# A change to a kernel

A Trainium2 kernel in raw Bass. Each change is traced through the code before it is run; then its result is given, and at the end why.

## The inputs

From the reference program:

~~~python
D_MODEL = 1024
BATCH = 1
SEQ = 1024
DEPTH = 1
DEC_BATCH = 8
DEC_SEQ = 8
PAST_LEN = 1024
PAGE_SIZE = 128
HG_HEADS = 4
HG_DK = 128
HG_DV = 128
HG_KW = HG_HEADS * HG_DK
HG_WIDTH = HG_HEADS * HG_DV
HG_CHUNK = 32
FOX_HEADS = 8
FOX_DH = 64
FOX_WIDTH = FOX_HEADS * FOX_DH
Q_BLOCK = 128
D_FF = 4 * D_MODEL
N_BRANCH = 2
N_MOD = 6
RMS_EPS = 1e-6
SPLIT_SIZES = (HG_KW, HG_KW, HG_WIDTH, HG_WIDTH, FOX_WIDTH, FOX_WIDTH, FOX_WIDTH, FOX_HEADS, N_BRANCH * D_MODEL)
IN_COLS = sum(SPLIT_SIZES)
SPLIT_IDX = [int(i) for i in np.cumsum(SPLIT_SIZES)[:-1]]
kernel_name = "hybrid_hgrn2_fox_adaln_step"
_drawn_inputs = setup_inputs
def setup_inputs(seed: int = 0) -> dict:
    key = jax.random.key(seed)
    ks = jax.random.split(key, 32)
    f32 = jnp.float32
    def nrm(k, shape, scale):
        return jax.random.normal(k, shape, f32) * scale
    n_pages = PAST_LEN // PAGE_SIZE
    n_used = DEC_BATCH * n_pages
    n_phys = n_used + max(1, n_used // 4)
    page_table = jax.random.permutation(ks[0], n_phys)[:n_used].reshape(DEC_BATCH, n_pages).astype(jnp.int32)
    return {
        'x_prompt': nrm(ks[1], (BATCH, SEQ, D_MODEL), 1.0),
        'x_sample': nrm(ks[2], (DEC_BATCH, DEC_SEQ, D_MODEL), 1.0),
        'c_prompt': nrm(ks[3], (BATCH, D_MODEL), 1.0),
        'c_sample': nrm(ks[4], (DEC_BATCH, D_MODEL), 1.0),
        'cache_k': nrm(ks[5], (DEPTH, n_phys, PAGE_SIZE, FOX_HEADS, FOX_DH), 1.0),
        'cache_v': nrm(ks[6], (DEPTH, n_phys, PAGE_SIZE, FOX_HEADS, FOX_DH), 1.0),
        'cache_logf': jax.nn.log_sigmoid(2.0 + nrm(ks[7], (DEPTH, n_phys, PAGE_SIZE, FOX_HEADS), 1.0)),
        'state_hgrn': nrm(ks[8], (DEPTH, DEC_BATCH, HG_HEADS, HG_DK, HG_DV), 0.5),
        'page_table': page_table,
        'ada_w': nrm(ks[9], (DEPTH, D_MODEL, N_MOD * D_MODEL), 0.5 * D_MODEL ** -0.5),
        'ada_b': nrm(ks[10], (DEPTH, N_MOD * D_MODEL), 0.02),
        'norm_mix_pre': 1.0 + nrm(ks[11], (DEPTH, D_MODEL), 0.02),
        'norm_mix_post': 1.0 + nrm(ks[12], (DEPTH, D_MODEL), 0.02),
        'norm_mlp_pre': 1.0 + nrm(ks[13], (DEPTH, D_MODEL), 0.02),
        'norm_mlp_post': 1.0 + nrm(ks[14], (DEPTH, D_MODEL), 0.02),
        'w_in': nrm(ks[15], (DEPTH, D_MODEL, IN_COLS), D_MODEL ** -0.5),
        'hgrn_lower_bounds': nrm(ks[16], (DEPTH + 1, HG_KW), 0.1),
        'hgrn_onorm': 1.0 + nrm(ks[17], (DEPTH, HG_DV), 0.02),
        'fox_b_f': 2.0 + nrm(ks[18], (DEPTH, FOX_HEADS), 0.1),
        'w_br_h': nrm(ks[19], (DEPTH, HG_WIDTH, D_MODEL), HG_WIDTH ** -0.5),
        'w_br_f': nrm(ks[20], (DEPTH, FOX_WIDTH, D_MODEL), FOX_WIDTH ** -0.5),
        'w_out': nrm(ks[21], (DEPTH, D_MODEL, D_MODEL), D_MODEL ** -0.5),
        'w_mlp_up': nrm(ks[22], (DEPTH, D_MODEL, D_FF), D_MODEL ** -0.5),
        'w_mlp_down': nrm(ks[23], (DEPTH, D_FF, D_MODEL), D_FF ** -0.5),
    }
def setup_inputs(seed=0):
    import zlib
    import numpy as np
    out = dict(_drawn_inputs(seed))
    spreads = {}
    factors = {'norm_mix_pre': 2.936,
     'norm_mix_post': 62.491,
     'norm_mlp_pre': 80.337,
     'norm_mlp_post': 113.319,
     'hgrn_onorm': 23.368,
     'cache_v': 2.953,
     'cache_logf': 64.0,
     'cache_k': 3.017}
    for name, (base, spread) in spreads.items():
        noise = np.random.default_rng([zlib.crc32(name.encode()), seed]).standard_normal(out[name].shape)
        drawn = base * np.exp(spread * noise) if base else spread * noise
        out[name] = __import__('jax').numpy.asarray(drawn.astype(out[name].dtype))
    for name, factor in factors.items():
        out[name] = (out[name] * factor).astype(out[name].dtype)
    return out
~~~

## The kernel

This version passes the check below. Parts that the changes do not touch are left out, as marked.

~~~python
from contextlib import ExitStack
import concourse.bass as bass
from concourse import mybir
F32 = mybir.dt.float32
F32R = mybir.dt.float32r
BF16 = mybir.dt.bfloat16
I32 = mybir.dt.int32
ALU = mybir.AluOpType
ACT = mybir.ActivationFunctionType
AX = mybir.AxisListType.X
P = 128
NEG = -1e30
EPS = 1e-6
HG_CHUNK = 32
def build_layer(nc, x_prompt, x_sample, c_prompt, c_sample, cache_k, cache_v, cache_logf, state_hgrn, page_table,
# ... lines 16 to 19 left out
    _, L, D = x_prompt.shape
    NB, LS, _ = x_sample.shape
    TS = NB * LS
# ... lines 23 to 25 left out
    _, NPHYS, PAGE, FH, DH = cache_k.shape
    NPG = page_table.shape[1]
    PAST = NPG * PAGE
    HH, DK, DV = state_hgrn.shape[2:]
    HW, FW = HH * DK, FH * DH
# ... lines 31 to 33 left out
    G = FW // P
# ... lines 35 to 38 left out
    HS = TS // 4
# ... lines 40 to 52 left out
    U_OUT = U_MG + 2 * KD
# ... lines 54 to 67 left out
    cv_v = cache_v[0].rearrange("g p h d -> g p (h d)")
# ... lines 69 to 72 left out
    with ExitStack() as ctx:
# ... lines 74 to 77 left out
        def laid_over(name, at, n, dt=F32):
# ... lines 79 to 98 left out
        new_neg_room = sb("new_neg", [P, NB * (TS + LS)], BF16)
        new_neg = new_neg_room[:, 0:NB * TS].rearrange("p (b k) -> p b k", k=TS)
        new_neg_own = new_neg_room[:, :].rearrange("p (b k) -> p b k", k=TS + LS)[:, :, 0:LS]
        not_after = sb("not_after", [LS, P // LS, LS])
# ... lines 103 to 105 left out
        d_past = reset[0:TS, 0:PAST + LS]
# ... lines 107 to 116 left out
        half = sb("half", [P, NT + 1])
# ... lines 118 to 121 left out
        pages = sb("pages", [1, NB * NPG], I32)
# ... lines 123 to 128 left out
        work = sb("work", [P, WORK])
        def cut_r(at, n, rows=P):
# ... lines 131 to 169 left out
        scores_ready, max_ready, probs_ready, rinv_ready, probs_tr, pt_copied, pt_low, pv_done, o_copied = map(
            sem, ("scores_ready", "max_ready", "probs_ready", "rinv_ready", "probs_tr", "pt_copied", "pt_low", "pv_done",
                  "o_copied"))
        pick_set, r_spread, r_copied = map(sem, ("pick_set", "r_spread", "r_copied"))
        sk_landed, sv_landed = [sem("sk_landed0"), sem("sk_landed1")], [sem("sv_landed0"), sem("sv_landed1")]
# ... lines 175 to 208 left out
        def phase_end(eng, me, k, wait=True):
# ... lines 210 to 215 left out
        def split_hi(act, n, slot, landed, slot_free=False, home=None):
            act.wait_ge(raw_landed[slot], landed)
# ... lines 218 to 258 left out
        past_lf = reset[:, 0:NPG * NB * FH].rearrange("p (g b h) -> p g b h", b=NB, h=FH)
# ... lines 260 to 273 left out
        d_two, pick = u_lo[:, 0, 0:PAST + LS], u_lo[:, 1, 0:P]
        sK, sKT, sV = cut(0, NPG, FW), cut(4096, G, PAST), cut(8192, NPG, FW)
        sP = cut(12288, PAST + TS)
        sPT = cut(13376, NPG + 1, P)
# ... lines 278 to 298 left out
        q_by_b_room = cut(ring + 3392, NB * (TS + LS))
        q_by_b = q_by_b_room[:, 0:NB * TS].rearrange("p (b t) -> p b t", t=TS)
        q_by_b_own = q_by_b_room.rearrange("p (b t) -> p b t", t=TS + LS)[:, :, 0:LS]
# ... lines 302 to 313 left out
        ORDER = [0, 1, 2, 3, NT, 4, 5, 6, 7]
# ... lines 315 to 321 left out
        def token_cols(s):
            return slice(P * ORDER[s], P * ORDER[s] + token_rows(s))
# ... lines 324 to 408 left out
            return 16 * g + 4 * b + p
        STEPS = [4 if kind == "U" else 7 for kind, g, b, p in JOBS]
        FIRST = [sum(STEPS[0:q]) for q in range(NQ + 1)]
        PRODUCTS = [(q, i) for q in range(NQ) for i in range(STEPS[q])]
        DOWN_NO = [sum(kind == "D" for kind, g, b, p in JOBS[0:q]) for q in range(NQ + 1)]
        EVICTED = [(q, i) for q in range(NQ) for i in range(4 if JOBS[q][0] == "U" else 7)]
        FIRST_BANK = FIRST
        def block_end(e):
            return FIRST[JOBS.index(("D", e // 16, e // 4 % 4, 3)) + 1]
        def finished_in(q):
            if q and JOBS[q - 1][0] == "U" and q - 1 != LAST_UP and JOBS[q][0] == "U":
                return JOBS[q - 1]
            if q > 4 and JOBS[q - 1][0] == "D" and JOBS[q][0] == "U":
                return JOBS[q - 5]
            return None
        LAST_UP = max(q for q in range(NQ) if JOBS[q][0] == "U")
        def act_evictions(q):
            return 4 * (q - DOWN_NO[q]) + DOWN_NO[q]
        def job_bank(m):
            return bank((4, 5, 2, 3, 0, 1)[m % 6], 0, H)
        def weight_of(n):
            q, i = PRODUCTS[n]
            raw = mw_raw[q % 2]
            if JOBS[q][0] == "U":
                return raw[:, i // 2, 4 * (i % 2):4 * (i % 2) + 4, :]
            return (raw[:, 0, 0:4, :], w_sum[0], w_sum[1], raw[:, 0, 4:8, :], w_sum[2], w_sum[3], raw[:, 1, 4:8, :])[i]
        A_DONE = JOBS.index(("D", 0, NHB - 1, 3)) + 1
        FIN_AT = [FIRST[A_DONE] + 2 * f for f in range(NF)]
        LAST_BANKS = [(4, 5, 2, 3, 0, 1)[(FIRST[NQ] - 1 - back) % 6] for back in range(6)]
        LATE = sorted((0, 2, 4), key=lambda at: -min(LAST_BANKS.index(at), LAST_BANKS.index(at + 1)))
        FIN_BANK = [[6, 6, 6, 6, 6], [6, LATE[0], LATE[1], LATE[2], 6]]
        fin_tok = [[words(at, 1024, rows=P if f < 4 else 2 * HS)
                    for f, at in enumerate((U_AT[2], 23680, 23680 + 4 * H, 26632, 51688))],
                   [words(U_AT[0] + 1024 * f, 1024, rows=P if f < 4 else 2 * HS) for f in range(NF)]]
        post2_p = [words(U_AT[3], 1024), words(17408, 1024)]
        post2_s = [words(U_AT[3] + 1024, 1024, rows=2 * HS), words(18432, 1024, rows=2 * HS)]
        x1_last = words(27752, 1024)
        y_samples = words(52712, KD, 2, HS)
        def fin_tile_at(g, f):
            return f if g == 0 else (2, 3, 0, 1, 4)[f]
        def fin_rows(f):
            return P if f < 4 else 2 * HS
        def fin_psum(g, f):
            at = 512 * FIN_BANK[g][f]
            return psum[0:fin_rows(f), at:at + 1024]
        def pt_column(e, kb):
            low = (e // 2 + 1) // 2
            return 2048 + P * kb if kb < low else 2560 + P * (kb - low)
        def score_span(a, gg):
            n = P * (a // 2 + 1)
# ... lines 459 to 464 stand in the diff
            return v[:, d, 1:NC].unsqueeze(2).broadcast_to([P, NB, LS])
        block = ctx.enter_context(nc.Block())
        @block.sync
        def _(sp):
            sp.dma_start(c_rows[0:KD, :], c_prompt[0].rearrange("(k p) -> k p", p=P)).then_inc(c_landed, 16)
            sp.dma_start(c_rows[KD:NC * KD, :], c_sample.rearrange("b (k p) -> (b k) p", p=P)).then_inc(c_landed, 16)
            for t in range(0, NT, 2):
                sp.dma_start(xall[:, t, :], xp_v[:, t, :]).then_inc(x_landed[t // 2], 16)
            sp.sem_inc(raw_landed[0], 16)
            def load_ada(k):
                sp.dma_start(ada_ring[k % 6], ada_v[:, k, 0:2048]).then_inc(ada_landed[k % 6], 16)
            def load(n, slot, src, width=P):
                if not (isinstance(n, int) and n < 2):
                    sp.wait_ge(w_lo_ready, n - 1)
                    if not isinstance(n, int):
                        past_waits(sp, "sp")
                sp.dma_start(w_raw[:, slot, :].rearrange("p (k n) -> p k n", n=width), src)\
                    .then_inc(raw_landed[slot], 16)
            for k in range(KD):
                if k >= 6:
                    sp.wait_ge(ada_used, k - 5)
                load_ada(k)
            load(U_FOX, U_FOX % 2, w_in_v[:, :, O_FK:O_FK + P])
            for g in range(G):
                for j, off in enumerate((O_FK, O_FQ, O_FV)):
                    if g or j:
                        n, slot, _ = number(U_FOX, 0, 0, 3 * g + j)
                        load(n, slot, w_in_v[:, :, off + P * g:off + P * g + P])
            def load_heads(first, last):
                for i in range(first, last):
# ... lines 495 to 502 stand in the diff
            def page_numbers(b):
                return [sp.value_load(pages[0:1, bass.ds(b * NPG + g, 1)], min_val=0, max_val=NPHYS - 1)
                        for g in range(NPG)]
            load_heads(0, 2)
            sp.wait_ge(pages_landed, 16)
            page = page_numbers(0)
            sp.wait_ge(qk_split, G)
            sp.wait_ge(new_stashed, G)
            sp.wait_ge(tok_copied, 6 * G)
            for t in range(6):
                load_page(page, sK, ck_v, sk_landed, t)
            sp.dma_start(k_sample[0].rearrange("b l h d -> (b l) (h d)"), k_new_tok[:, :]).then_inc(rows_stored, 16)
            sp.dma_start(v_sample[0].rearrange("b l h d -> (b l) (h d)"), v_new[:, :]).then_inc(rows_stored, 16)
            sp.wait_ge(lf_out_copied, 1)
            sp.dma_start(logf_prompt[0, 0].rearrange("(t p) h -> p t h", p=P),
                         lf_out[:, 0:NT * FH].rearrange("p (t h) -> p t h", h=FH)).then_inc(rows_stored, 16)
            sp.dma_start(logf_sample[0].rearrange("b l h -> (b l) h"), lf_out[0:TS, NT * FH:NT * FH + FH])\
                .then_inc(rows_stored, 16)
            sp.wait_ge(pv_done, NT * G)
            sp.wait_ge(kv_stored, 32 * G)
            for t in range(6, NPG):
                load_page(page, sK, ck_v, sk_landed, t)
            page = page_numbers(1)
            for e in order:
                sp.wait_ge(done_of[e], 2)
            for part in range(2):
                sp.wait_ge(sk_tr, 4 * part + 4)
                load_pages(page, sK, ck_v, sk_landed, part)
            with sp.Fori(1, NB - 1) as b:
                page = page_numbers(b + 1)
                for part in range(2):
                    sp.wait_ge(sk_tr, 8 * b + (4 * part + 4))
                    past_waits(sp, "sp")
                    load_pages(page, sK, ck_v, sk_landed, part)
            load_heads(2, 4 * HH)
            with sp.Fori(0, KD // 2) as it:
                for dd in range(2):
                    for j in range(2):
                        n, slot, _ = number(U_MG, 4, it, 2 * dd + j)
                        load(n, slot, w_in_v[:, :, bass.ds((2 * it + dd) * P + (O_MG + j * D), P)])
            def load_out(k):
                load(U_OUT + k, (U_OUT + k) % 2, w_out_v[:, OUT_ORDER[k]:OUT_ORDER[k] + 1, :], width=1024)
            def load_x(s):
                src = xs_v if ORDER[s] == NT else xp_v[:, ORDER[s], :]
                sp.dma_start(x_tok[s % 3][0:token_rows(s), :], src).then_inc(x_landed[s % 3], 16)
            def load_rows(v, row_p, row_s, landed):
                sp.dma_start(row_p.rearrange("p (d x) -> p d x", x=P),
                             rows_of[0, v].unsqueeze(0).broadcast_to([P, KD, P])).then_inc(landed, 16)
                for b in range(NB):
                    sp.dma_start(row_s[LS * b:LS * b + LS, :].rearrange("p (d x) -> p d x", x=P),
                                 rows_of[1 + b, v].unsqueeze(0).broadcast_to([LS, KD, P])).then_inc(landed, 16)
            load_out(0)
            load_out(1)
            sp.wait_ge(unit_done, U_OUT)
            for i in range(2):
                sp.wait_ge(merged_stored[i], 16 * (KD - 2) // 2)
            for d in range(KD - 2):
                if d >= 3:
                    sp.wait_ge(x_landed[d % 3], 32 + 16)
                sp.dma_start(merged_home(d), merged_dram[d].rearrange("p (j c) -> p j c", c=2 * P))\
                    .then_inc(x_landed[d % 3], 16)
            for k in range(2, 4):
                load_out(k)
            for e in order:
                sp.wait_ge(done_of[e], 5)
            for s in range(3):
                load_x(s)
            load_out(4)
            sp.wait_ge(rows_stored, 64 + 16)
            for v in range(3):
                load_rows(v, rows_p[v], rows_s[v], rows_landed)
                load_out(5 + v)
            def load_weights(q):
                kind, g, b, p = JOBS[q]
                if q >= 2:
                    sp.wait_ge(mw_lo, FIRST[q - 1])
                for half in (1, 0):
                    if kind == "U":
                        at = P * (8 * b + 4 * half + p)
                        src = w_up_v[:, :, at:at + P]
                    else:
                        at = P * (4 * half + p)
                        src = w_dn_v[:, 8 * b:8 * b + 8, at:at + P]
                    sp.dma_start(mw_raw[q % 2][:, half, :, :], src).then_inc(mw_landed[q % 2], 16)
            def load_post2(g):
                sp.dma_start(post2_p[g].rearrange("p (d x) -> p d x", x=P),
                             rows_of[0, 3].unsqueeze(0).broadcast_to([P, KD, P])).then_inc(rows_landed, 16)
                for i in range(NB // 2):
                    sp.dma_start(post2_s[g][LS * i:LS * i + LS, :].rearrange("p (d x) -> p d x", x=P),
                                 rows_of[1 + 4 * g + i, 3].unsqueeze(0).broadcast_to([LS, KD, P]))\
# ... lines 593 to 625 left out
        def _(pool):
# ... lines 627 to 640 left out
            pool.memset(half[:, :], -0.5)
# ... lines 642 to 654 left out
            chunks_only(chunk_mask_s[:, :], TS, LS)
            keep(batch_mask[:, :], 0, [[-LS, NB]], 1, 0.0)
            pool.drain()
            keep(batch_mask[:, :], LS - 1, [[LS, NB]], -1, 0.0)
            for part in range(4):
                pool.affine_select(out=pick_cols[:, :], in_=pick_cols[:, :], compare_op=ALU.not_equal, fill=-1.0,
                                   base=-32 * part, pattern=[[-1, FH + 2]], channel_multiplier=1)
                pool.drain()
            for b in range(NB):
                pool.affine_select(out=neg_pick_s[:, :].rearrange("p (g j q) -> p g j q", j=4, q=LS),
                                   in_=neg_pick_s[:, :].rearrange("p (g j q) -> p g j q", j=4, q=LS),
                                   compare_op=ALU.not_equal, fill=-1.0, base=-FH * b,
                                   pattern=[[-2, G], [-1, 4], [0, LS]], channel_multiplier=1)
                pool.drain()
            keep(not_after[:, :, :], 0, [[0, P // LS], [1, LS]], -1, 0.0)
# ... lines 670 to 672 left out
            for first, last, step in ((0, 4, 2), (4, NT + 1, 5)):
                pool.wait_ge(x_norm, step)
                nc.gpsimd.tensor_tensor(stat[:, first:last], stat[:, first:last], half[:, first:last], ALU.pow)\
                    .then_inc(x_norm, 1)
            pool.wait_ge(hs_step, 3)
            nc.gpsimd.tensor_sub(h_lo[:, :, L:T], junk[:, 0:KD * TS].rearrange("p (d t) -> p d t", t=TS),
                                 h_hi[:, :, L:T].bitcast(F32)).then_inc(hs_step, 1)
            phase_end(pool, "pool", 1)
            pool.memset(scan_ones, 1.0).then_inc(pool_zeroed, 1)
            for head in range(2):
                other = slice(64 * (1 - head), 64 * (1 - head) + 64)
                pool.memset(k_bias[head][other, :].bitcast(F32), 0.0)
            pool.drain().then_inc(pool_zeroed, 1)
            pool.wait_ge(pages_landed, 16)
            pool.wait_ge(lf_ready, 1)
            for b in range(NB):
                pool.dma_start(d_past[FH * b:FH * b + FH, PAST:PAST + LS], lf_T[:, L + LS * b:L + LS * b + LS])\
                    .then_inc(lf_new_moved, 16)
            def pick_heads(g):
                for head in range(2):
                    other = slice(64 * (1 - head), 64 * (1 - head) + 64)
                    pool.tensor_copy(q_pick[head][other, :],
                                     pick_cols[other, bass.ds(2 * g + head, 1)].broadcast_to([64, L]))
                pool.drain().then_inc(pick_set, 1)
            pool.wait_ge(lf_ready, 2)
            pick_heads(0)
            with pool.Fori(0, G // 2) as it:
                for gg in range(2):
                    g = 2 * it + gg
                    pool.wait_ge(acc_read, 6 * it + (U_FOX + 3 * gg + 3))
                    pool.tensor_copy(q_new[:, bass.ds(g, 1), :].rearrange("p a b -> p (a b)"), fqT[:, L:T])
                    pool.tensor_copy(k_new[:, bass.ds(g, 1), :].rearrange("p a b -> p (a b)"), fkT[:, L:T])
                    pool.drain().then_inc(new_stashed, 1)
                    pool.wait_ge(tok_copied, 6 * g + 6)
                    pool.dma_start(kp_v[:, :, bass.ds(g * P, P)], f_ktok).then_inc(kv_stored, 16)
                    pool.dma_start(vp_v[:, :, bass.ds(g * P, P)], f_vtok).then_inc(kv_stored, 16)
                    for i in range(NB // G):
                        b = (NB // G) * g + i
                        for j in range(NPG):
                            page = pool.value_load(pages[0:1, bass.ds(b * NPG + j, 1)], min_val=0, max_val=NPHYS - 1)
                            pool.dma_start(past_lf[:, j, bass.ds(b, 1), :].rearrange("p a h -> p (a h)"),
                                           cl_v[bass.ds(page, 1), :, :].rearrange("a p h -> p (a h)"))\
                                .then_inc(past_logf_landed, 16)
                    pool.wait_ge(scores_ready, 16 * g + 16)
                    past_waits(pool, "pool")
                    pick_heads(g + 1)
            pool.wait_ge(kv_stored, 32 * G)
            phase_end(pool, "pool", 2)
            pool.memset(sQ, 0.0).then_inc(pool_zeroed, 1)
            def value_pages(b, after=None):
                page = [pool.value_load(pages[0:1, bass.ds(b * NPG + t, 1)], min_val=0, max_val=NPHYS - 1)
                        for t in range(NPG)]
                for t in range(NPG):
# ... lines 726 to 733 stand in the diff
            phase_end(pool, "pool", 3)
            pool.memset(q_by_b_room, 0.0)
            pool.memset(reset[:, :], 1.0)
            pool.drain()
            pool.memset(reset[:, 0:L:HG_CHUNK], 0.0)
            pool.memset(reset[:, L:T:LS], 0.0)
            pool.memset(h_ms, 1.0)
            pool.memset(to_end, 1.0)
            pool.memset(a_mask[0], 0.0)
            pool.memset(a_mask[1], 0.0)
            pool.memset(a_mask_s, 0.0)
            pool.drain().then_inc(pool_zeroed, 1)
            pool.sem_inc(states_free, 1)
            with pool.Fori(0, HH) as h:
                pool.dma_start(s_states, state_hgrn[0, :, bass.ds(h, 1), :, :].rearrange("b a k v -> k b (a v)"))\
                    .then_inc(s0_landed, 16)
                pool.wait_ge(eb_ready, 2 * h + 2)
                past_waits(pool, "pool")
                pool.tensor_copy(to_end[:, :, 2:3], decay_of(3))
                pool.drain()
                for c in (1, 0):
                    nc.gpsimd.tensor_tensor(to_end[:, :, c:c + 1], to_end[:, :, c + 1:c + 2], decay_of(c + 1), ALU.mult)
                    pool.drain()
                nc.gpsimd.tensor_tensor(tile_decay.unsqueeze(2), to_end[:, :, 0:1], decay_of(0), ALU.mult)
                pool.drain().then_inc(hg_prep, 1)
                pool.wait_ge(hg_ops, 3 * h + 1)
                past_waits(pool, "pool")
                pool.tensor_copy(q_from1[:, :, 0:HG_CHUNK], in_tiles(hQ[:, 0:L], 2, 3))
                pool.tensor_copy(q_from0[:, :, 0:HG_CHUNK], in_tiles(hQ[:, 0:L], 1, 2))
                pool.drain().then_inc(hg_prep, 1)
                pool.wait_ge(hms_ready, h + 1)
                nc.gpsimd.tensor_tensor(h_ms, h_ms, half[:, :], ALU.pow).then_inc(hrstd, 1)
                pool.wait_ge(s_ready, NT * h + NT)
                past_waits(pool, "pool")
                pool.dma_start(s_prompt[0, 0, bass.ds(h, 1), :, :].rearrange("a k v -> k (a v)"), states[NT % 4])\
                    .then_inc(state_stored, 16)
                pool.wait_ge(s_new_ready, h + 1)
                past_waits(pool, "pool")
                pool.dma_start(s_sample[0, :, bass.ds(h, 1), :, :].rearrange("b a k v -> k b (a v)"), s_states)\
                    .then_inc(state_stored, 16)
                pool.wait_ge(state_stored, 32 * h + 32)
                pool.sem_inc(states_free, 1)
            phase_end(pool, "pool", 4)
            def load_br(d):
                pool.dma_start(br_raw[:, 0:HH, :], w_bh_v[:, :, bass.ds(d * P, P)]).then_inc(br_landed, 16)
                pool.dma_start(br_raw[:, HH:HH + G, :], w_bf_v[:, :, bass.ds(d * P, P)]).then_inc(br_landed, 16)
            load_br(0)
            pool.memset(c_wide, 0.0)
            pool.drain()
# ... lines 783 to 793 left out
            def rstd(cell, done):
                nc.gpsimd.tensor_scalar(cell, cell, EPS, None, ALU.add)
                pool.drain()
                nc.gpsimd.tensor_tensor(cell, cell, half[0:cell.shape[0], 0:1], ALU.pow).then_inc(done, 1)
# ... lines 798 to 823 left out
            def sample_columns(g):
                pool.wait_ge(y_added, 4 * NHB * (g + 1) + g)
                for (upper, half), cell in CELL.items():
                    pool.tensor_copy(y_samples[:, 4 * upper:4 * upper + 4, half, :], yT[:, :, cell, H - HS:H])
                pool.drain().then_inc(fin_sample, 1)
            def fin_scale(g, f):
# ... lines 830 to 833 left out
                nc.gpsimd.tensor_tensor(cell, cell, half[0:fin_rows(f), 0:1], ALU.pow).then_inc(y_rstd, 1)
            def fin_store(g, f):
                pool.wait_ge(fin_scaled, NF * g + f + 1)
                dst = yp_v[:, 4 * g + fin_tile_at(g, f), :] if f < 4 else ys_v[2 * HS * g:2 * HS * (g + 1), :]
                pool.dma_start(dst, fin_tok[g][f], accum_op=ALU.add)\
# ... lines 839 to 853 left out
        def _(act):
            copy, ACTIVATE = nc.scalar.copy, nc.scalar.activation
            def hi(base, per, it, j):
                n, slot, landed = number(base, per, it, j)
                split_hi(act, n, slot, landed)
# ... lines 859 to 861 left out
            def rows(at, n, src):
                act.dma_start(vec_rows[at:at + n, :], src).then_inc(vecs_landed, 16)
# ... lines 864 to 928 left out
            def heads(it, first=False):
                for gg in range(2):
                    g = 2 * it + gg
                    for j, (dst, scale) in enumerate(((fkT, 1.0), (fqT, float(DH) ** -0.5), (fvT, 1.0))):
# ... lines 933 to 941 left out
                        ACTIVATE(dst, acc(slot), ACT.Copy, scale=scale)
                        for head in range(2):
                            own, other = (slice(64 * x, 64 * x + 64) for x in (head, 1 - head))
# ... lines 945 to 983 left out
            def odd_keys(b):
                for t in range(1, NPG, 2):
# ... lines 986 to 988 left out
            def sample(b, last=False):
                act.wait_ge(smax_ready, b + 1)
                ACTIVATE(sP, psum[:, 0:PAST + TS], ACT.Exp, bias=nmax[:, 0:1], accum_out=sums[:, 0:1])
# ... lines 992 to 1035 left out
            def merged_high(e):
# ... lines 1037 to 1041 left out
                for dst, src in zip(merged_parts(0, d), merged_source(d)):
                    ACTIVATE(dst, src, ACT.Copy).then_inc(h_raw, 1)
            def out_high(k):
                n, slot, landed = number(U_OUT, 0, 0, k)
                split_hi(act, n, slot, landed, slot_free=True, home=out_hi[k])
# ... lines 1047 to 1053 left out
            def merge_pair(it, first=False, last=False):
                for dd in range(2):
                    begin, end = first and dd == 0, last and dd == 1
                    for j, dst in enumerate((gate_h, gate_f)):
# ... lines 1058 to 1063 left out
                        ACTIVATE(dst, acc(1 if begin and j == 0 else 0), ACT.Sigmoid).then_inc(acc_read, 1)
# ... lines 1065 to 1091 left out
                    if not last:
                        past_waits(act, "act")
                        act.dma_start(merged_dram[bass.ds(2 * it + dd, 1), :, :].rearrange("a p n -> p (a n)"),
# ... lines 1095 to 1105 left out
            def token_squares(s, src, ready, cell, done):
                act.wait_ge(ready, s + 1)
                ACTIVATE(sq_out[0:token_rows(s), :], src, ACT.Square, scale=1.0 / 32.0, accum_out=cell)
# ... lines 1109 to 1115 left out
            def high_part(s):
                act.wait_ge(h_tr, NT + s + 1)
                src = h2_cols(s)
                if ORDER[s] == NT:
                    src = src.rearrange("p k (j c) -> p k j c", c=HS)
                ACTIVATE(tokens_of(h_hi, s), src, ACT.Copy).then_inc(h2_hi, 1)
# ... lines 1122 to 1186 left out
            def relu_out(q, tile):
# ... lines 1188 to 1190 left out
                for half in range(2):
                    ACTIVATE(u_new[:, CELL[tile, half], :], job_bank(FIRST_BANK[q] + 2 * tile + half), ACT.Relu)\
# ... lines 1193 to 1234 left out
        def _(dve):
# ... lines 1236 to 1268 left out
            v.tensor_scalar(new_neg_own, bank(6, P, P + LS).unsqueeze(1).broadcast_to([P, NB, LS]), -NEG, NEG,
# ... lines 1270 to 1276 left out
            def times_norm(dst, row, weight, plus_one):
                w = vec[:, weight:weight + KD].unsqueeze(2).broadcast_to([P, KD, NC])
                v.scalar_tensor_tensor(dst[:, :, :], mod[:, row * KD:row * KD + KD, :], 1.0 if plus_one else 0.0, w,
# ... lines 1280 to 1282 left out
            hs_tmp = junk[:, 0:KD * TS].rearrange("p (d b l) -> p d b l", b=NB, l=LS)
            dve.wait_ge(hs_step, 1)
            v.tensor_tensor(hs_tmp, bank(1).rearrange("p (d b l) -> p d b l", b=NB, l=LS),
                            pre1[:, :, 1:NC].unsqueeze(3).broadcast_to([P, KD, NB, LS]), ALU.mult)
            dve.drain()
            v.tensor_tensor(hs_tmp, hs_tmp, mod[:, 0:KD, 1:NC].unsqueeze(3).broadcast_to([P, KD, NB, LS]), ALU.add)
# ... lines 1289 to 1326 left out
            def token_copy(g, i, src, dst):
                dve.wait_ge(tok_tr, 6 * g + i + 1)
                v.tensor_copy(dst, src).then_inc(tok_copied, 1)
            def mixed_block(g, i):
# ... lines 1331 to 1333 left out
                v.tensor_mul(mix[:, bass.ds(g, 1), P * i:P * i + P].rearrange("p a b -> p (a b)"),
                             bank(6, 0, P), r_rows[i % 2]).then_inc(o_copied, 1)
            def heads(it, first=False):
                for gg in range(2):
                    g = 2 * it + gg
                    for j in range(3):
# ... lines 1340 to 1346 left out
                        if j < 2:
                            dve.wait_ge(acc_read, 6 * it + (U_FOX + 3 * gg + j + 1))
                            for head in range(2):
                                own, other = (slice(64 * x, 64 * x + 64) for x in (head, 1 - head))
                                if j == 0:
                                    v.tensor_sub(k_parts[head][other, 0:L], fkT[own, 0:L],
                                                 k_parts[head][own, 0:L].bitcast(F32))
                                else:
                                    v.tensor_sub(q_pick[head][own, :], fqT[own, 0:L],
                                                 q_hi[head][own, 0:L].bitcast(F32))
                        if j == 1:
                            dve.drain().then_inc(qk_split, 1)
                            token_copy(g, 0, bank(6), f_ktok[:, 0:4, :].rearrange("p a b -> p (a b)"))
                            token_copy(g, 1, bank(7), f_ktok[:, 4:8, :].rearrange("p a b -> p (a b)"))
                            token_copy(g, 2, bank(6, 0, P, rows=TS), k_new_tok[:, bass.ds(g * P, P)])
                    def row_sums(e):
                        at = 2 * (e // 2 % 2)
                        dve.wait_ge(probs_ready, 16 * g + e + 1)
                        if e >= 4:
                            dve.wait_ge(r_spread, NT * g + e // 2 - 1)
                        v.reciprocal(rinv[:, at:at + 2], sums[:, e - 1:e + 1]).then_inc(rinv_ready, 1)
                    for a in range(17):
                        e = a - 1
                        if a >= 4 and a % 2 == 0:
                            mixed_block(g, a // 2 - 2)
                        if a < 16:
                            at, n = score_span(a, gg)
                            dve.wait_ge(scores_ready, 16 * g + a + 1)
                            v.tensor_reduce(nmax[:, a % 2:a % 2 + 1], psum[:, at:at + n], axis=AX, op=ALU.max,
                                            negate=True).then_inc(max_ready, 1)
                        if a == 1:
                            token_copy(g, 3, bank(6), f_vtok[:, 0:4, :].rearrange("p a b -> p (a b)"))
                            token_copy(g, 4, bank(7), f_vtok[:, 4:8, :].rearrange("p a b -> p (a b)"))
                            token_copy(g, 5, bank(1, 0, P, rows=TS), v_new[:, bass.ds(g * P, P)])
                        if a and a % 2 == 0:
                            row_sums(e)
                        if 2 <= e < 16:
                            m = (e // 2 + 1) // 2
                            dve.wait_ge(probs_tr, 16 * g + e + 1)
                            dve.wait_ge(pv_done, NT * g + e // 2)
                            v.tensor_copy(probsT[e % 2][:, 0:m, :].rearrange("p a b -> p (a b)"),
                                          psum[:, 2048:2048 + P * m]).then_inc(pt_low, 1)
                    mixed_block(g, NT - 1)
                    dve.wait_ge(kv_stored, 32 * g + 32)
            heads(0, first=True)
            with dve.Fori(1, G // 2) as it:
                heads(it)
            dve.wait_ge(lf_tr, 1)
            v.tensor_tensor_scan(d_past[:, 0:PAST], scan_ones, psum[0:TS, 1536:1536 + PAST], 0.0, ALU.mult,
                                 ALU.add)
            dve.drain()
            dve.wait_ge(lf_new_moved, 16 * NB)
# ... lines 1399 to 1407 stand in the diff
                    v.tensor_copy(sQ[64 * i:64 * i + 64, :, LS * i:LS * i + LS],
                                  q_new[64 * i:64 * i + 64, :, bass.ds(b * LS, LS)])
                    v.tensor_scalar(pick[64 * i:64 * i + 64, :], neg_pick_s[:, :], batch_mask[:, bass.ds(b, 1)], None,
                                    ALU.mult)
                v.tensor_copy(sNeg, new_neg[:, bass.ds(b, 1), :].rearrange("p a k -> p (a k)"))
                dve.drain().then_inc(sq_ready, 1)
            def even_keys(b):
                for t in range(0, NPG, 2):
                    dve.wait_ge(sk_tr, 8 * b + (t + 1))
                    v.tensor_copy(sKT[:, :, P * t:P * t + P], bank(3 + t % 4 // 2).rearrange("p (g c) -> p g c", c=P))\
                        .then_inc(sk_copied_dve, 1)
            def largest(b):
                dve.wait_ge(ss_ready, b + 1)
                v.tensor_reduce(nmax[:, 0:1], psum[:, 0:PAST + TS], axis=AX, op=ALU.max, negate=True)\
                    .then_inc(smax_ready, 1)
            def mixed(b, src=bank(2, 2 * P, 3 * P)):
                dve.wait_ge(so_tr, b + 1)
                for i in range(2):
                    last = v.tensor_copy(
                        mix[64 * i:64 * i + 64, 0:G, bass.ds(b * LS + L, LS)],
                        src[64 * i:64 * i + 64, :].rearrange("p (g c) -> p g c", c=32)
                        [:, :, LS * i:LS * i + LS])
                return last
            def sample(b, first=False, last=False, before_last=False):
                if not last:
                    even_keys(b + 1)
                dve.wait_ge(sp_tr, b + 1)
                v.tensor_copy(sPT[:, 0:4, :].rearrange("p a b -> p (a b)"), bank(0 if last else 3))
                if not first:
                    mixed(b - 1)
                v.tensor_copy(sPT[0:TS, NPG, :], bank(2, P, 2 * P, rows=TS)).then_inc(spt_ready, 1)
                v.reciprocal(rinv[:, 0:1], sums[:, 0:1])
                if not last:
                    largest(b + 1)
                if not (last or before_last):
                    queries(b + 2)
                dve.drain()
                if first:
                    dve.wait_ge(rows_stored, 64)
                dve.wait_ge(spv_done, b + 1)
                v.tensor_scalar(sO, bank(7, 0, P), rinv[:, 0:1], None, ALU.mult).then_inc(so_copied, 1)
            queries(0)
            even_keys(0)
            largest(0)
            queries(1)
            sample(0, first=True)
            with dve.Fori(1, NB - 2) as b:
                sample(b)
            sample(NB - 2, before_last=True)
            sample(NB - 1, last=True)
            lo(U_HG, 4, 0, 1)
            mixed(NB - 1, src=bank(6, 0, P))
# ... lines 1460 to 1464 left out
            def head(h, last=False):
                dve.wait_ge(acc_read, 4 * h + (U_HG + 1))
                om, lbh = omlb[:, bass.ds(h, 1)], lb[:, bass.ds(h, 1)]
# ... lines 1468 to 1483 left out
                v.tensor_tensor(by_batch(hK[:, L:T]), by_batch(hN[:, L:T]), chunk_ends(hE[:, L:T], LS), ALU.mult)
# ... lines 1485 to 1534 left out
                for b in range(NB):
                    end = L + LS * (b + 1) - 1
# ... lines 1537 to 1547 left out
                mixed_head = mix[:, bass.ds(h + G, 1), :].rearrange("p a b -> p (a b)")
                for i, (a, b, src) in enumerate(((L, T, bank(2, 0, TS)), (0, L, psum[:, 3072:3072 + L]))):
                    dve.wait_ge(ho_tr, 2 * h + i + 1)
                    v.scalar_tensor_tensor(mixed_head[:, a:b], src, vec[:, V_ON:V_ON + 1], hS[:, a:b], ALU.mult,
# ... lines 1552 to 1558 left out
            def merged_low(e):
                d = OUT_ORDER[e]
                for i, src in enumerate(merged_source(d)):
                    dve.wait_ge(h_raw, 2 * KD + 2 * e + i + 1)
                    v.tensor_sub(merged_parts(1, d)[i], src, merged_parts(0, d)[i].bitcast(F32))\
# ... lines 1564 to 1568 left out
            def merge_pair(it, first=False, last=False):
                for dd in range(2):
# ... lines 1571 to 1598 left out
                    dst = merged_home(KD - 1) if end else merged_new[dd].rearrange("p (j c) -> p j c", c=2 * P)
                    v.tensor_add(dst, gate_h[:, 0:L].rearrange("p (j c) -> p j c", c=2 * P),
                                 gate_f[:, 0:L].rearrange("p (j c) -> p j c", c=2 * P))
                    v.tensor_add(merged_ends[:, bass.ds(2 * it + dd, 1), :].rearrange("p a b -> p (a b)"),
# ... lines 1603 to 1606 left out
                    v.tensor_tensor(mod[:, bass.ds(at, 4), :], bank(7, 0, P).rearrange("p (m x) -> p m x", x=32)[:, :, 0:NC],
                                    vec[:, bass.ds(at, 4)].unsqueeze(2).broadcast_to([P, 4, NC]), ALU.add)\
# ... lines 1609 to 1651 left out
            def low_part(s):
                dve.wait_ge(h2_hi, s + 1)
                src = h2_cols(s)
                if ORDER[s] == NT:
                    src = src.rearrange("p k (j c) -> p k j c", c=HS)
                v.tensor_sub(tokens_of(h_lo, s), src, tokens_of(h_hi, s).bitcast(F32)).then_inc(h_split, 1)
# ... lines 1658 to 1718 left out
            def combine(job, part):
                _, g, b, p = job
                e = up_count(g, b, p)
                dve.wait_ge(u_squared, 2 * e + (1 if part == 0 else 2))
                if part >= 2:
                    dve.wait_ge(u_combined, 4 * e + (1, 3)[part - 2])
                dst, x, y = ((4, 0, 1), (5, 2, 0), (6, 2, 4), (7, 3, 6))[part]
                v.tensor_sub(u_new[:, dst, :], u_new[:, x, :], u_new[:, y, :]).then_inc(u_combined, 1)
# ... lines 1727 to 1777 left out
            for n, (q, i) in enumerate(PRODUCTS):
                up, p = JOBS[q][0] == "U", JOBS[q][3]
                if i == 0 and finished_in(q):
                    if JOBS[q - 1][0] == "U":
                        for part in range(4):
                            combine(JOBS[q - 1], part)
# ... lines 1784 to 1792 left out
                if q == LAST_UP and i == 3:
                    for part in range(4):
                        combine(JOBS[q], part)
# ... lines 1796 to 1816 left out
        def _(pe):
# ... lines 1818 to 1845 left out
            tr(bank(6, P, P + LS), not_after[:, :, :].rearrange("p h q -> p (h q)"), ident[0:LS, 0:LS])
# ... lines 1847 to 1877 left out
            def heads(it, first=False):
                for gg in range(2):
                    g = 2 * it + gg
                    def four(src, dst, first):
                        for t in range(4):
                            last = tr(bank(dst, P * t, P * t + P), src[:, P * (first + t):P * (first + t) + P],
                                      ident[:, :])
                        last.then_inc(tok_tr, 1)
                    def scores(a):
# ... lines 1887 to 1889 left out
                        queries = slice(P * i, P * i + P)
# ... lines 1891 to 1898 left out
                    def mixed_values(i):
# ... lines 1900 to 1914 left out
                        for kb in range(i + 1):
                            for j in range(2):
                                rows = slice(DH * j, DH * j + DH)
# ... lines 1918 to 1966 left out
            pe.wait_ge(past_logf_landed, 16 * NB * NPG)
            for g in range(NPG):
# ... lines 1969 to 1977 left out
            def keys(b):
                for t in range(NPG):
# ... lines 1980 to 1990 left out
            def scores(b, first=False):
# ... lines 1992 to 1994 left out
                for c in range(2):
                    by_pair(bank(c), lambda g: sQ[:, g, :], lambda g: sKT[:, g, 512 * c:512 * c + 512], True, False)
                    mm(bank(c), pick, d_two[:, 512 * c:512 * c + 512], start=False, stop=True)
                if not first:
                    pe.wait_ge(spt_ready, b)
                new = bank(2, 0, TS)
                by_pair(new, lambda g: sQ[:, g, :], lambda g: k_new[:, g, :], True, False)
                mm(new, ident_b[:, :], sNeg, start=False, stop=False)
                mm(new, pick, d_two[:, PAST:PAST + LS].unsqueeze(1).broadcast_to([P, NB, LS]), start=False,
# ... lines 2004 to 2008 left out
            def sample(b, first=False, last_one=False):
# ... lines 2010 to 2015 left out
                for t in range(NPG):
                    tr(bank((0 if last_one else 3) if t < 4 else 6, P * (t % 4), P * (t % 4) + P), sP[:, P * t:P * t + P], ident[:, :])
                tr(bank(2, P, 2 * P, rows=TS), sP[:, PAST:PAST + TS], ident[:, :])
# ... lines 2019 to 2027 left out
                for t in range(NPG):
                    if t % 4 == 0:
                        pe.wait_ge(sv_landed[t // 4], 64 * b + 64)
                    last = by_pair(bank(7, 0, P), lambda g: sPT[:, t, 32 * g:32 * g + 32],
                                   lambda g: sV[:, t, P * g:P * g + P], t == 0, False)
                    if t % 4 == 3:
                        last.then_inc(spv_half, 1)
                by_pair(bank(7, 0, P), lambda g: sPT[0:TS, NPG, 32 * g:32 * g + 32], lambda g: v_new[:, P * g:P * g + P],
# ... lines 2036 to 2048 left out
            def head(h, first=False):
# ... lines 2050 to 2064 left out
                for t in range(NT + 1):
                    if t < NT:
                        cols = slice(P * t, P * t + P)
# ... lines 2068 to 2070 left out
                        for j, later in enumerate((q_from0[:, t, :], q_from1[:, t, :], hQ[:, P * t + 96:P * t + P])):
                            rows = slice(HG_CHUNK * j, HG_CHUNK * j + HG_CHUNK)
                            mm(out[rows, HG_CHUNK * (j + 1):P], hK[:, P * t + HG_CHUNK * j:P * t + HG_CHUNK * (j + 1)], later,
                               start=True, stop=True)
                        for j in range(CP):
                            own = slice(HG_CHUNK * j, HG_CHUNK * j + HG_CHUNK)
                            at = slice(P * t + HG_CHUNK * j, P * t + HG_CHUNK * (j + 1))
# ... lines 2078 to 2249 left out
            def up_product(n):
                q, i = PRODUCTS[n]
                _, g, b, p = JOBS[q]
                tile, part = i // 2, i % 2
                pe.wait_ge(mw_lo, n + 1)
                outs = [job_bank(FIRST_BANK[q] + 2 * tile + half) for half in range(2)]
                if part == 0:
                    for half in range(2):
                        bank_free(FIRST_BANK[q] + 2 * tile + half)
                for k in range(4):
                    for w, m in ((ring_hi, h_hi), (ring_hi, h_lo), (ring_lo, h_hi)):
                        for half in range(2):
                            at = H * (2 * g + half)
                            last = mm(outs[half], w[n % RING][:, k, :], m[:, 4 * part + k, at:at + H],
                                      start=(part == 0 and k == 0 and w is ring_hi and m is h_hi),
                                      stop=(part == 1 and k == 3 and w is ring_lo))
# ... lines 2266 to 2289 left out
            def fin_transposed(g, f):
# ... lines 2291 to 2301 left out
                for c in range(KD):
                    src = y_samples[:, c, :, :].rearrange("p h c -> p (h c)") if f == 4 else \
                        yT[:, c % 4, CELL[c // 4, t // 2], P * (t % 2):P * (t % 2) + P]
                    last = tr(psum[0:fin_rows(f), at + P * c:at + P * c + P], src, ident[:, :])
# ... lines 2306 to 2352 left out
~~~

## The check

Each version is built for the chip and then run in the instruction-level simulator with its race detector on. The run must end, and the outputs must be finite and agree with the reference within bounds. A version can fail by a data race, a semaphore race, a deadlock, NaN or inf, wrong values, a read of memory that it has not written, or a refusal by the build. The simulator fills memory that was never written with NaN and refuses most reads of bytes that still belong to an earlier tile.

## Change 1, to the kernel above

~~~diff
--- before.py
+++ after.py
@@ -459,6 +459,15 @@
             if a < 2 and gg == 1:
                 return 1536 + 512 * a, n
             return 1024 * (a % 2) + (0 if n <= 512 else 512 - n // 2), n
+        ROWS = 4
+        def page_home(dst, t):
+            part = P // ROWS
+            at, half = part * (t % ROWS), ROWS * (t // ROWS)
+            return dst[at:at + part, half:half + ROWS, :].rearrange("p a b -> p (a b)")
+        def page_rows(src, page):
+            return src[bass.ds(page, 1), :, :].rearrange("a (p j) n -> p (a j n)", j=ROWS)
+        def key_order(ap):
+            return ap[:, 0:PAST].rearrange("p (h q j) -> p h j q", q=P, j=ROWS)
         def by_batch(ap):
             return ap.rearrange("p (b l) -> p b l", l=LS)
         def per_batch(v, d):
@@ -495,8 +504,7 @@
                     h, off = i // 4, (O_HF, O_HQ, O_HI, O_HG)[i % 4]
                     load(U_HG + i, (U_HG + i) % 2, w_in_v[:, :, off + P * h:off + P * h + P])
             def load_page(page, dst, src, landed, t):
-                sp.dma_start(dst[:, t, :], src[bass.ds(page[t], 1), :, :].rearrange("a p n -> p (a n)"))\
-                    .then_inc(landed[t // (NPG // 2)], 16)
+                sp.dma_start(page_home(dst, t), page_rows(src, page[t])).then_inc(landed[t // (NPG // 2)], 16)
             def load_pages(page, dst, src, landed, part):
                 for t in range(NPG // 2 * part, NPG // 2 * part + NPG // 2):
                     load_page(page, dst, src, landed, t)
@@ -726,8 +734,7 @@
                     if after and t % 4 == 0:
                         pool.wait_ge(spv_half, 2 * b + (t // 4 - 1))
                         past_waits(pool, "pool")
-                    pool.dma_start(sV[:, t, :], cv_v[bass.ds(page[t], 1), :, :].rearrange("a p n -> p (a n)"))\
-                        .then_inc(sv_landed[t // 4], 16)
+                    pool.dma_start(page_home(sV, t), page_rows(cv_v, page[t])).then_inc(sv_landed[t // 4], 16)
             value_pages(0)
             with pool.Fori(1, NB) as b:
                 value_pages(b, after=True)
@@ -1399,9 +1406,15 @@
             v.tensor_tensor_scan(d_past[:, PAST:PAST + LS], scan_ones[:, 0:LS], d_past[:, PAST:PAST + LS],
                                  d_past[:, PAST - 1:PAST], ALU.mult, ALU.add)
             phase_end(dve, "dve", 2)
-            v.tensor_copy(d_two[0:TS, :], d_past)
+            past_of = [d_two[i * TS:i * TS + TS, 0:PAST].rearrange("p (h j q) -> p h j q", j=ROWS, q=P) for i in range(2)]
+            new = slice(PAST, PAST + LS)
+            v.tensor_copy(d_two[0:TS, new], d_past[:, new])
+            for half in range(2):
+                v.tensor_copy(past_of[0][:, half], key_order(d_past)[:, half])
             dve.drain()
-            v.tensor_sub(d_two[TS:2 * TS, :], d_past, d_two[0:TS, :].bitcast(F32))
+            v.tensor_sub(d_two[TS:2 * TS, new], d_past[:, new], d_two[0:TS, new].bitcast(F32))
+            for half in range(2):
+                v.tensor_sub(past_of[1][:, half], key_order(d_past)[:, half], past_of[0][:, half].bitcast(F32))
             dve.wait_ge(pool_zeroed, 3)
             def queries(b):
                 for i in range(2):
~~~

### Trace

1. The diff, in order.
- Hunk 1 adds `ROWS = 4`, `page_home`, `page_rows` and `key_order`: views of sK or sV, of a DRAM page, and of a 1024-column row.
- Hunk 2 changes `load_page` on SP (sK, semaphores `sk_landed[0..1]`).
- Hunk 3 changes the value loads on Pool (sV, `sv_landed[0..1]`).
- Hunk 4 changes the DVE fill of `d_two` from `d_past`, now in three parts for each of the two 64-row halves.

2. The constants. NPG = 1024/128 = 8, PAST = 1024, FW = 512, TS = 64, LS = 8, G = 4, NT = 8. `sK = cut(0, NPG, FW)` covers words 0 to 4095 of that region, and slot s covers words 512s to 512s+511. Before the change page t filled slot t on all 128 partitions.

3. The new home of a page. `part = 32`, `at = 32*(t % 4)`, `half = 4*(t // 4)`.
- t=0: partitions 0-31, slots 0-3.
- t=3: partitions 96-127, slots 0-3.
- t=4: partitions 0-31, slots 4-7.
- t=5: partitions 32-63, slots 4-7.
- t=7: partitions 96-127, slots 4-7.
The destination is 32 partitions by 2048 contiguous words. The source `"a (p j) n -> p (a j n)"` gives 32 rows of 4 x 512 contiguous words. The sizes agree. The partition comes from dim 0 only on the SBUF side, as the Trainium skill's DMA page requires. The offset 1 + 7 + PAGE stays within the tensor.

4. Does the key order agree everywhere? Page t, token 4p+j lands at partition q = 32*(t%4)+p, slot 4h+j with h = t//4. Its number in the sequence is 128t + 4p + j = 512h + 4q + j. `key_order` splits `(h q j)` into h, j, q, so h=1, q=2, j=3 reads column 512+8+3 = 523. It is written at `past_of` column 512h + 128j + q = 512+384+2 = 898. The key's transposed column is slot 7, partition 2, or 7*128+2 = 898. The bias matches the key.

5. Do the probabilities meet the right values? `sP[:, P * t:P * t + P]` is transposed to sPT slot t and multiplied by `sV[:, t, ...]`. sV uses the same `page_home`, so column 898 meets sV partition 2, slot 7, which is the same token. Sums and maxima do not depend on order. Only the new keys after PAST keep their own order, and `new = slice(PAST, PAST + LS)` copies those unpermuted. No wrong value comes from the permutation.

6. The DVE operands. `past_of[0][:, half]` is [64, 4, 128] with steps 128 and 1, and the input is [64, 4, 128] with steps 1 and 4. The output of the copies is partitions 0-63. The subtraction writes 64-127 from two inputs that both start at partition 0, so the two-input quadrant rule in the Trainium skill's VectorE page is not touched. A subtraction reads `d_two[0:TS]` after `dve.drain()`, with all three copies in front of it. Each column 0..1031 is written in both row halves: 0-511, 512-1023 and 1024-1031. The loop name `half` is now local to the DVE function, and the printed DVE lines never use the tensor `half`, so no printed line breaks.

7. Value loads. For b=0 all eight follow Pool's `phase_end(pool, "pool", 2)`. For b>=1 the wait at t=0 is `spv_half >= 2*b - 1`: at b=1 this is 1, set when PE has finished slots 0-3 of sample 0. Pages 0-3 write exactly slots 0-3. At t=4 the wait is 2, after slots 4-7. At b=7 they are 13 and 14. PE waits `sv_landed[t // 4]` at 64b+64 at the start of each half, all four DMAs of that half. A half is the right unit for the new layout.

8. Later key loads. For sample 1, part 0 waits `sk_tr >= 4` and writes slots 0-3; part 1 waits 8 and writes slots 4-7. In the loop at b=1 the values are 12 and 16, and at b=6 they are 52 and 56. Since `even_keys` takes `sk_tr` at 8b+t+1 per slot, four counts mean four transposed slots. These close. The wait by which PE takes the landed keys is on a left-out line; the sixteen-per-page count to `landed[t // 4]` has not changed.

9. First key loads, sample 0. The lines are
`sp.wait_ge(qk_split, G)`, `sp.wait_ge(new_stashed, G)`, `sp.wait_ge(tok_copied, 6 * G)`, `for t in range(6): load_page(...)`, and then, after some stores, `sp.wait_ge(pv_done, NT * G)`, `sp.wait_ge(kv_stored, 32 * G)`, `for t in range(6, NPG): load_page(...)`.
Here the unit is neither a half nor adjusted by the diff. Before, t=0..5 wrote words 0-3071 and t=6,7 wrote 3072-4095. So what protects words 3072-4095 now? Pages 4 and 5 write `dst[0:64, 4:8, :]`, words 2048-4095 on partitions 0-63. That includes slots 6 and 7, issued before either late wait.

10. What may still use those words at that time? The late waits name the users: `pv_done` reaches NT*G = 32 only after the last head pair's last probability-value product, and `kv_stored` reaches 128 only after Pool's DMAs out of `f_ktok` and `f_vtok` have landed. `tok_copied >= 24` is met by `token_copy(g, 5, ...)` at a == 1 of g=3. After that DVE still has a = 2 to 16 of the same pair, with PE products counted by `pv_done` up to 32, and Pool only then issues `pool.dma_start(kp_v..., f_ktok)` and `vp_v..., f_vtok` (`pool.wait_ge(tok_copied, 6 * g + 6)`). So at the issue of pages 4 and 5 those readers have hardly begun.

11. Could something else order them? Between the two loops SP waits, ahead of the two late waits, only `lf_out_copied`, and the stores it issues come after the page loads. `tok_copied` orders the writes of the token tiles, not their later reads by PE or by the stores. No wait of SP ahead of these page loads covers `pv_done` 32 or `kv_stored` 128. The exact tenants of words 3072-4095 are laid out in left-out lines; the split at page 6 with those two waits is the printed evidence that something there is read until then. Nothing else after the two waits, apart from pages 6 and 7 of sample 0, writes sK before the sample-1 loads, which have their own waits.

12. Could the overlap fall only on partitions 64-127? A token tile such as `f_ktok`, filled by `bank(6)` over all 128 partitions, or a probabilities tile of 128 query rows, spans partitions 0-63 too. The suspicion stands: DMA writes of pages 4 and 5 to words 3072-4095 are unordered with the PE reads or the outgoing DMA reads of the last prompt head pair.

13. Weighing. The permutation, DVE operands, value loads and later key loads hold. The fault lies in the sample-0 key prefetch: `range(6)` was right for one slot per page, but two of those six pages now reach the two slots held back for `pv_done` and `kv_stored`. The missing order exists on every schedule, so the race detector is expected to report it before any compare of values; corrupted prompt values or K/V rows would be only a consequence.

Verdict before the run: it fails with a data race (chance of passing: 5 in 100).

### Result

The version failed with a data race.

~~~text
RaceCondition: Single-core race (core 0)
WRITE(work) without proper synchronization with prior op READ(work) which is PE instruction #1768, but this WRITE is only synchronized with PE instructions through #1757. The current op is SDMA packets on HWDGE queue of SP (qSPDynamicHW) engines 0,1,2,3,4,5,6,7,8,9,10,11,12,13,14,15 (#32 on engine 0).
Prior Instruction I-11686 :  PE Matmult wait:S[pt_copied]>=50 out=[dt.float32@psum_set+3072:[[4096, 64], [1, 128]]] in=[dt.float32@work_set+7360:[[16580, 128], [1, 128]], dt.float32@work_set+3264:[[16580, 128], [1, 64]]] start_tensor_calc=True stop_tensor_calc=True tile_size=(128, 64) tile_position=(0, 0) 
Current Instruction I-196 :  SP DMACopy out=[dt.float32@work_set+2048:[[16580, 32], [1, 2048]], R64[SP_bcreg0_lo:SP_bcreg0_hi]] in=[dt.float32@in_cache_k_set:R[SP_tmp_194][[2048, 32], [1, 2048]], R64[SP_bcreg0_lo:SP_bcreg0_hi]] queue=qSPDynamicHW mode=Copy oob_is_err=True cce_op=AluOpType.bypass single_packet=False ant_dge_precooked=True  update:S[sk_landed1]+=16
~~~

## Trying a fix

Step 9 found this: the write at `work` 2048, 32 partitions by 2048 words, is page 4, and covers the 64 words at 3264 read by PE #1768; SP is ordered only through #1757. Pages 4 and 5 must wait for `pv_done` and `kv_stored`.

~~~diff
--- before.py
+++ after.py
@@ -518,5 +518,5 @@
             sp.wait_ge(new_stashed, G)
             sp.wait_ge(tok_copied, 6 * G)
-            for t in range(6):
+            for t in range(NPG // 2):
                 load_page(page, sK, ck_v, sk_landed, t)
             sp.dma_start(k_sample[0].rearrange("b l h d -> (b l) (h d)"), k_new_tok[:, :]).then_inc(rows_stored, 16)
@@ -529,5 +529,5 @@
             sp.wait_ge(pv_done, NT * G)
             sp.wait_ge(kv_stored, 32 * G)
-            for t in range(6, NPG):
+            for t in range(NPG // 2, NPG):
                 load_page(page, sK, ck_v, sk_landed, t)
             page = page_numbers(1)
~~~

The early loads now write only words 0 to 2047, which the old pages 0 to 3 wrote at the same point. Every write to 2048 and above follows both late waits. Each `sk_landed` still gains 64, and no printed wait before `pv_done` needs the moved pages. The remaining risk is a second fault in the permuted bias or in a left-out wait for landed keys; steps 4, 6 and 8 make that small. Chance of passing: 92 in 100.

The patched version passed the check.

The run confirms that the new split removes the reported race and that no second fault shows in the simulator; the patched version was not run on a chip. The patch cures the fault and keeps the new layout. It gives up issuing pages 4 and 5 before `pv_done` and `kv_stored`. Whether those two pages need `kv_stored` as well rests on left-out layout lines. The printed value and later key loads already wait by half.

## Why change 1 failed

The deciding rule: a load into words still in use must be ordered after their last reader. Before the change, the split at page 6 protected these words: pages 0 to 5 ended at word 3071, and pages 6 and 7, which fill the words above, stood behind the two late waits.

A chip could be harmed too: by the Trainium skill engines run independently and order only through semaphores, so keys could land over values that PE has yet to read.

The trace in hindsight. The forecast of a data race was right, and step 9 decided it.

Step 3 is false in "The offset 1 + 7 + PAGE stays within the tensor": no such offset exists; `page_rows` takes one page, 32 rows of 2048 words = 65536 = 128 x 512, its index bounded by `max_val=NPHYS - 1`.

Steps 10 to 12 rested on left-out layout lines and inferred the tenants from the waits. The result settles that PE reads some of the contested words on all 128 partitions, so the partitions that page 4 writes are hit. The message does not show a collision with the outgoing stores. The pass of the patched version supports steps 4 to 8 in the simulator.

To carry over. When a load's footprint changes, as here from one slot per page to part of several slots, recompute the words each early-issued load reaches, and check every hard-coded split of a prefetch loop against the waits between its two parts.
